# A change to a kernel

A Trainium2 kernel in raw Bass. Each change is traced through the code before it is run; then its result is given, and at the end why.

## The inputs

From the reference program:

~~~python
D_MODEL = 1024
BATCH = 1
SEQ = 128
DEPTH = 4
DEC_BATCH = 1
DEC_SEQ = 512
PAST_LEN = 128
GRID_W = 64
N_MIXERS = 3
N_LAYERS_A = (DEPTH + 2) // 3
N_LAYERS_B = (DEPTH + 1) // 3
N_LAYERS_C = DEPTH // 3
N_MOD = 6
D_FF = 4 * D_MODEL
DEEPNORM_ALPHA = (2.0 * DEPTH) ** 0.25
DEEPNORM_BETA = (8.0 * DEPTH) ** -0.25
LN_EPS = 1e-5
RW_HEAD = 64
RW_HEADS = D_MODEL // RW_HEAD
RW_DECAY_RANK = 64
RW_ICL_RANK = 64
RW_GATE_RANK = 128
RW_GN_EPS = 64e-5
AT_HEAD = 64
AT_HEADS = D_MODEL // AT_HEAD
AT_KV_HEADS = AT_HEADS // 4
Q_BLOCK = 128
ROPE_THETA = 10000.0
DN_HEADS = 8
DN_HEAD_K = D_MODEL // DN_HEADS
DN_HEAD_V = D_MODEL // DN_HEADS
DN_CONV = 3
DN_CHUNK = 64
kernel_name = 'hybrid_dit_rwkv7_gqa_gdn_step'
~~~

The reference program's inputs, by name, type and shape:

~~~text
x_prompt: float32 [1, 128, 1024]
x_sample: float32 [1, 512, 1024]
state_rwkv: float32 [1, 2, 2, 16, 64, 64]
cache_k: float32 [1, 1, 128, 4, 64]
cache_v: float32 [1, 1, 128, 4, 64]
state_delta: float32 [1, 1, 2, 8, 128, 128]
c: float32 [1, 1024]
c_ctx: float32 [1024]
w_mod: float32 [4, 1024, 6144]
b_mod: float32 [4, 6144]
ln_g: float32 [4, 2, 1024]
ln_b: float32 [4, 2, 1024]
w_fc1: float32 [4, 1024, 4096]
w_fc2: float32 [4, 4096, 1024]
rw_mu: float32 [2, 6, 1024]
rw_wrkv: float32 [2, 3, 1024, 1024]
rw_w0: float32 [2, 2, 1024]
rw_w1: float32 [2, 2, 1024, 64]
rw_w2: float32 [2, 2, 64, 1024]
rw_a0: float32 [2, 2, 1024]
rw_a1: float32 [2, 2, 1024, 64]
rw_a2: float32 [2, 2, 64, 1024]
rw_g1: float32 [2, 1024, 128]
rw_g2: float32 [2, 128, 1024]
rw_kk: float32 [2, 1024]
rw_ka: float32 [2, 1024]
rw_rk: float32 [2, 16, 64]
rw_gn_g: float32 [2, 1024]
rw_gn_b: float32 [2, 1024]
rw_wo: float32 [2, 1024, 1024]
at_wqkv: float32 [1, 1024, 1536]
at_qn: float32 [1, 64]
at_kn: float32 [1, 64]
at_wo: float32 [1, 1024, 1024]
dn_win: float32 [1, 1024, 4128]
dn_conv: float32 [1, 3, 3072]
dn_alog: float32 [1, 2, 8]
dn_dtb: float32 [1, 2, 8]
dn_ng: float32 [1, 128]
dn_wo: float32 [1, 1024, 1024]
~~~

## The kernel

This version passes the check below. Parts that the changes do not touch are left out, as marked.

~~~python
from contextlib import ExitStack, contextmanager
import concourse.bass as bass
import numpy as np
from concourse import mybir
F32 = mybir.dt.float32
F32R = mybir.dt.float32r
I32 = mybir.dt.int32
ACT = mybir.ActivationFunctionType
ALU = mybir.AluOpType
AX = mybir.AxisListType
P = 128
D = 1024
DEPTH = 4
NB = D // P
LAT, CTX = 512, 128
# ... lines 16 to 46 left out
V_MU = V_LN + DEPTH * 2 * 2 * NB
V_END = V_MU + RW_LAYERS * 6 * NB
def constant_table():
# ... lines 50 to 56 left out
    t[:, K_MEAN:K_MEAN + P] = 1.0 / D
# ... lines 58 to 98 left out
def buffers(nc):
    with ExitStack() as stack:
        count = [0]
        def sb(name, *shape, dt=F32):
            return stack.enter_context(nc.sbuf_tensor(unique(name), [P, *shape], dt))
        def banks(n):
            return [stack.enter_context(nc.psum_tensor(unique(f"bank{b}"), [P, 512], F32)) for b in range(n)]
# ... lines 106 to 110 left out
def mod_at(layer, piece):
    return (layer * 6 + piece) * NB
def start(nc, g):
    with phase(nc, "loaded", "sig") as s, nc.Block() as block:
# ... lines 115 to 123 left out
            act.wait_ge(s["loaded"], 80)
            nc.scalar.activation(g.silu[:, :, :], g.cond[:, :, :], ACT.Sigmoid).then_inc(s["sig"], 1)
        @block.vector
# ... lines 127 to 137 stand in the diff
        nc.vector.tensor_scalar_add(part, part, 1.0)
def selection_table():
    t = np.zeros((P, 2), np.float32)
# ... lines 141 to 143 left out
def modulation(nc, g, n_slabs):
    slabs = list(range(n_slabs))
    with buffers(nc) as (sb, banks), phase(
            nc, f"w_loaded:{MOD_RING}", "sel_loaded", "padded", "sums_ready", "rows_ready", "cols_ready", "cols_added") as s:
        ring, rows = sb("mod_ring", MOD_RING, NB, NS), sb("mod_rows", 2, NS)
        silu32, sel = sb("silu32", NB, 32), sb("sel", 2)
        bank = banks(4)
        with nc.Block() as block:
            @block.sync
            def _(sp):
                sp.dma_start(sel[:, :], g.d["mod_sel"]).then_inc(s["sel_loaded"], 16)
                for n, slab_n in enumerate(slabs):
                    if n >= MOD_RING:
                        sp.wait_ge(s["sums_ready"], n - MOD_RING + 1)
                    sp.dma_start(ring[:, n % MOD_RING].rearrange("p k n -> p (k n)"),
                                 g.d["w_mod"][slab_n]).then_inc(s["w_loaded"][n % MOD_RING], 16)
            @block.tensor
            def _(pe):
                def columns_of(n):
                    pe.wait_ge(s["rows_ready"], n + 1)
                    if n >= 2:
                        pe.wait_ge(s["cols_added"], n - 1)
                    for m in range(MOD_BLOCKS):
                        last = nc.tensor.matmul(bank[2 + n % 2][:, 2 * m:2 * m + 2], rows[:, n % 2, m * P:(m + 1) * P], sel[:, :],
# ... lines 168 to 171 left out
                for n in range(len(slabs)):
                    pe.wait_ge(s["w_loaded"][n % MOD_RING], 16 * (n // MOD_RING + 1))
                    if n >= 2:
# ... lines 175 to 181 stand in the diff
                        columns_of(n - 1)
                columns_of(len(slabs) - 1)
            @block.scalar
            def _(act):
                for n in range(len(slabs)):
# ... lines 187 to 193 stand in the diff
                dve.wait_ge(s["padded"], 1)
                nc.vector.tensor_copy(silu32[:, :, 0:2], g.silu[:, :, :]).then_inc(s["padded"], 1)
                for n, slab_n in enumerate(slabs):
                    dve.wait_ge(s["cols_ready"], n + 1)
                    here = slice(slab_n * MOD_BLOCKS, (slab_n + 1) * MOD_BLOCKS)
                    for c in range(2):
                        last = nc.vector.tensor_tensor(g.mods[:, here, c:c + 1].rearrange("p n o -> p (n o)"),
# ... lines 201 to 207 stand in the diff
        for c, (hs, xs) in enumerate(((H_LAT, S_LAT), (H_CTX, S_CTX))):
            last = nc.vector.tensor_scalar(g.h[:, b, hs], g.x[:, b, xs], g.mods[:, scale + b, c:c + 1],
                                           g.mods[:, shift + b, c:c + 1], ALU.mult, ALU.add)
        if done is not None:
# ... lines 212 to 220 left out
class Splitter:
    def __init__(self, nc, s, sb, w):
        self.nc, self.s, self.w = nc, s, w
        self.raw = sb("ring", 2, NB, 2 * P)
# ... lines 225 to 229 left out
    def upper(self, act, i, per, n):
        act.wait_ge(self.s["w_loaded"][n % 2], at(i, 8 * per, 16 * (n // 2 + 1)))
        act.wait_ge(self.s["mm_done"], at(i, 2 * per, 2 * n + 2))
        self.nc.scalar.copy(self.hi[:, n % 2], self.raw[:, n % 2]).then_inc(self.s["wh_ready"], 1)
# ... lines 234 to 237 left out
    def product(self, acc, n, m, k, x_hi, x_lo, first, end):
        parts = ((self.hi, x_hi), (self.hi, x_lo), (self.lo, x_hi))
        for q, (wt, x) in enumerate(parts):
            for h in range(2):
                last = self.nc.tensor.matmul(acc[h][:, 0:HALF], wt[:, n % 2, k, m * P:(m + 1) * P],
                                             x[:, k, h * HALF:(h + 1) * HALF], start=first and q == 0, stop=end and q == 2)
# ... lines 244 to 246 left out
def projection(nc, g, w, n_pairs, out=None, keep=None, mix=None, load=None):
# ... lines 248 to 250 left out
    with buffers(nc) as (sb, banks), phase(nc, *names) as s:
        ring = Splitter(nc, s, sb, w)
        x_hi, x_lo = (sb(n, NB, T, dt=F32R) for n in ("src_hi", "src_lo"))
        stage = sb("stage", UNITS, T) if keep is None else None
        src = sb("src", 2, HW) if mix is not None else sb("src", NB, T) if load is not None else None
        bank = banks(8)
        acc = [(bank[2 * u], bank[2 * u + 1]) for u in range(UNITS)]
        def source(b):
            if mix is not None:
                return token_parts(src, b % 2)
            return ((src[:, b, :], slice(0, T)),) if load is not None else token_parts(g.h, b)
        with nc.Block() as block:
            @block.sync
            def _(sp):
                if load is not None:
                    for b in range(NB):
                        sp.dma_start(src[:, b, :], load[b]).then_inc(s["src_loaded"][b], 16)
                        if b == 1:
                            ring.load(sp, 0, PER, 0)
                else:
                    ring.load(sp, 0, PER, 0)
                ring.load(sp, 0, PER, 1)
                with sp.Fori(1, n_pass) as i:
                    for n in range(PER):
                        ring.load(sp, i, PER, n)
            @block.tensor
            def _(pe):
                pe.sem_inc(s["mm_done"], 4)
                with pe.Fori(0, n_pass) as i:
                    for n in range(PER):
                        pe.wait_ge(s["wl_ready"], at(i, PER, n + 3))
                        for m in range(2):
                            u = 2 * n + m
                            pe.wait_ge(s["evacuated"], at(i, UNITS, u + 1))
                            for k in range(NB):
                                if u == 0:
                                    pe.wait_ge(s["src_ready"], k + 1)
                                last = ring.product(acc[u], n, m, k, x_hi, x_lo, k == 0, k == NB - 1)
# ... lines 289 to 358 left out
def mlp(nc, g, w, delta):
# ... lines 360 to 362 left out
    with buffers(nc) as (sb, banks), phase(nc, *names) as s:
        ring = Splitter(nc, s, sb, w)
# ... lines 365 to 367 left out
        bank = banks(8)
# ... lines 369 to 533 left out
        last = nc.tensor.transpose(w.y_bank[h][:, (2 + n) * P:(3 + n) * P], w.x0[h][:, 1, n, :], g.ident)
# ... lines 535 to 614 left out
def low_rank(nc, g, j, low):
    with buffers(nc) as (sb, banks), phase(nc, "loaded", "mixed", "mm_done", "evacuated") as s:
        wt = sb("low_w", 3, NB, P)
        xi = sb("low_x", 2, NB, HW)
        bank = banks(4)
        with nc.Block() as block:
# ... lines 621 to 635 left out
            def _(pe):
                pe.wait_ge(s["loaded"], 16)
                for n in range(3):
# ... lines 639 to 641 left out
                    for k in range(NB):
                        nc.tensor.matmul(bank[2 * (n % 2)][:, :], wt[:, n, k, :], xi[:, n % 2, k, H_LAT],
                                         start=(k == 0), stop=(k == NB - 1))
                        last = nc.tensor.matmul(bank[2 * (n % 2) + 1][:, 0:CTX], wt[:, n, k, :], xi[:, n % 2, k, H_CTX],
# ... lines 646 to 648 left out
            def _(act):
                for n, fn in enumerate((ACT.Tanh, ACT.Copy, ACT.Sigmoid)):
                    act.wait_ge(s["mm_done"], n + 1)
                    nc.scalar.activation(low[:, n, S_LAT], bank[2 * (n % 2)][:, :], fn)
                    nc.scalar.activation(low[:, n, S_CTX], bank[2 * (n % 2) + 1][:, 0:CTX], fn).then_inc(s["evacuated"], 1)
STEPS = NCHUNK
ORDER = (8, 9, 0, 1, 2, 3, 4, 5, 6, 7)
PAIRS = NB
SLOTS = PAIRS * NGROUP
ROWS = P // 2
# ... lines 659 to 665 stand in the diff
NEWTON, ROOT_GUESS = 3, 0x5f3759df
ROOT_LINKS = 2 + 4 * NEWTON
Q = C // 2
# ... lines 669 to 692 left out
def pieces_before(n_slabs):
    count, mod_count, n = {}, {}, 0
    for c in range(-1, PAIRS + 1):
        for q in range(LEVELS_PER_PAIR):
            mod_count[c, q] = n
            n += q in Q_MOD and slab_at(c, q, n_slabs) is not None or q in Q_COLS and bool(columns_at(c, q, n_slabs))
# ... lines 699 to 701 left out
def slab_at(c, q, n_slabs):
    n = c * len(Q_MOD) + Q_MOD.index(q)
    return n if 0 <= c < PAIRS and n < n_slabs else None
def columns_at(c, q, n_slabs):
    first = c * len(Q_MOD) + Q_COLS.index(q) * MOD_GROUP
    return range(first, min(first + MOD_GROUP, n_slabs)) if 0 <= c < PAIRS else ()
def steps_at(e, s, n=None):
    first = s * 2 * C if e else LAT if s == 0 else (s - 1) * 2 * C
    return slice(first, first + 2 * C) if n is None else slice(first + n * C, first + (n + 1) * C)
def both_ways(plain):
    return (plain, plain[:, ::-1])
def rwkv_heads(nc, g, j, low, first_slab, MODS):
    turn, mod_turn = pieces_before(MODS)
    names = ["in_loaded:2", "rk_loaded", "v_turned", "cols_loaded", "coefs", "squared", "k_guess", "k_root", "rate_plus", "scanned",
             "decay_in", "decay_inv", "key_gain", "icl_plus", "keys", "keys_added", "bonus_in",
             "operands", "rt_ready", "kt_ready", "dcol",
             "prod", "masked", "tok_ps", "tok_ready", "lt_ready", "x0_ps", "x0_copied",
# ... lines 719 to 725 stand in the diff
        hcols, half, ka2 = sb("hcols", PAIRS, W_COLS), sb("half", PAIRS, 4), sb("ka2", PAIRS, 2)
        bk, ar = sb("bt_kt", 2, 2, 2, T), sb("at_rt", 2, 2, 2, T)
        ld, gc, eb = sb("ld", 2, T), sb("gc", 2, T), sb("decays", 2, NCHUNK, C + 1)
# ... lines 729 to 733 left out
        dcol = sb("dcol", 2, 2, NCHUNK)
        nk, nkr, nv, nvr = sb("nk", 10), sb("nkr", 10), sb("nv", 10), sb("nvr", 10)
        newton_k, newton_v = sb("newton_k", 2, 10), sb("newton_v", 2, 10)
# ... lines 737 to 743 stand in the diff
        x0 = spare[:, 4096:4352].rearrange("p (w u c) -> p w u c", w=2, u=4)
        lt = spare[:, 4608:5120].rearrange("p (r u c) -> p r u c", r=2, u=4)
        prod_bank, (y_bank, x_bank, xt_bank, c_bank, o_bank, m_bank) = (lambda b: (b[0:2], b[2:8]))(banks(8))
        i64 = table[:, TB_I64:TB_I64 + C]
        rows = [slice(0, C), slice(C, P)]
        col = lambda i, n: hcols[:, i, n:n + 1]
        four = lambda bank: bank[:, 0:4 * Q]
# ... lines 751 to 753 left out
        decay_at = lambda e, first: eb[:, e, :, first:first + C]
# ... lines 755 to 768 left out
        with nc.Block() as block:
            @block.sync
            def _(sp):
                def load(i):
                    sp.dma_start(vv[:, i % 2, 0, :], g.d["rkv"][i + 2 * NB]).then_inc(s["in_loaded"][i % 2], 16)
                    sp.dma_start(hw[:, i % 2, :], g.d["rw_head"][i + j * NB, :, 0:3 * P]).then_inc(s["in_loaded"][i % 2], 16)
                    sp.dma_start(s0[:, i % 2, :], g.d["rw_state"][i + j * NB]).then_inc(s["in_loaded"][i % 2], 16)
# ... lines 776 to 810 stand in the diff
                        load_rk(c + 2)
# ... lines 812 to 818 stand in the diff
            @block.gpsimd
            def _(pool):
                pool.wait_ge(s["cols_loaded"], 32)
# ... lines 822 to 825 left out
                nc.gpsimd.memset(silu32[:, :, :], 0.0).then_inc(s["coefs"], 1)
                pool.wait_ge(s["coefs"], 5)
                nc.gpsimd.tensor_copy(silu32[:, :, 0:2], g.silu[:, :, :]).then_inc(s["coefs"], 1)
# ... lines 829 to 839 left out
                def prologue(i, q):
# ... lines 841 to 844 left out
                    for e, when in enumerate((3, 5)):
                        if q == when:
                            pool.wait_ge(s["m_free"], turn[i - 1, Q_RATE[2 * e + 1]] + 1)
# ... lines 848 to 885 left out
            def _(act):
# ... lines 887 to 889 left out
                def prologue(i, c, q):
                    p = i % 2
                    if q == Q_KSUM:
                        act.wait_ge(s["m_ps"], turn[c, q] + 1)
                        if i >= 1:
                            act.wait_ge(s["k_root"], ROOT_LINKS * i)
                        nc.scalar.activation(nk[:, :], m_bank[:, 0:10], ACT.Identity, bias=g.eps_nrm).then_inc(s["m_free"], 1)
                    for e in range(2):
                        for h in range(2):
                            if q == Q_RATE[2 * e + h]:
                                act.wait_ge(s["m_ps"], turn[c, q] + 1)
# ... lines 901 to 903 left out
                                nc.scalar.activation(out, m_bank[:, 0:HALF], ACT.Tanh, bias=half[:, i, e:e + 1],
                                                     scale=0.5).then_inc(s["m_free"], 1)
                            if q == Q_ICL[2 * e + h]:
                                act.wait_ge(s["m_ps"], turn[c, q] + 1)
                                out = both_ways(bk[:, p, 0, e, :])[e][:, halves[h]]
                                nc.scalar.activation(out, m_bank[:, 0:HALF], ACT.Tanh, bias=half[:, i, 2 + e:3 + e],
                                                     scale=0.5).then_inc(s["m_free"], 1)
                    for e, (when_in, when_inv, when_key) in enumerate(((6, 7, 9), (8, 9, 12))):
# ... lines 912 to 922 left out
                        if q == when_key:
                            act.wait_ge(s["m_free"], turn[c, Q_ICL[2 * e + 1]] + 1)
                            nc.scalar.activation(bk[:, p, 1, e, :], bk[:, p, 0, e, :], ACT.Identity, bias=ka2[:, i, 1:2],
                                                 scale=ka2[:, i, 0:1]).then_inc(s["key_gain"], 1)
                    for h in range(2):
                        if q == Q_GATE[h]:
                            act.wait_ge(s["m_ps"], turn[c, q] + 1)
                            if i >= 2:
                                act.wait_ge(s["y_done"], i - 1)
                            nc.scalar.copy(gate[:, p, halves[h]], m_bank[:, 0:HALF]).then_inc(s["m_free"], 1)
                def epilogue(i, c, q):
                    for h in range(2):
                        if q == Q_CENTRE[h]:
                            act.wait_ge(s["m_ps"], turn[c, q] + 1)
                            if i >= 1:
                                act.wait_ge(s["y_stored"], 16 * i)
                            nc.scalar.activation(sq[:, halves[h]], m_bank[:, 0:HALF], ACT.Square)
                            nc.scalar.copy(cent[:, halves[h]], m_bank[:, 0:HALF]).then_inc(s["m_free"], 1)
                    if q == Q_VSUM:
                        act.wait_ge(s["m_ps"], turn[c, q] + 1)
                        if i >= 1:
                            act.wait_ge(s["v_root"], ROOT_LINKS * i)
                        nc.scalar.activation(nv[:, :], m_bank[:, 0:10], ACT.Identity, bias=g.eps_gn,
                                             scale=1.0 / C).then_inc(s["m_free"], 1)
# ... lines 947 to 949 left out
                for t, level, c, q in positions():
                    if inverts(t):
                        if level < LEVELS - 1:
                            act.wait_ge(s["x_ps"], (LEVELS - 1) * t + level + 1)
                            nc.scalar.copy(flat(xx[:, level % 2, 0, :, :]), four(x_bank)).then_inc(s["x_copied"], 1)
                            act.wait_ge(s["xt_ps"], LEVELS * t + level + 1)
                            last = nc.scalar.copy(flat(xx[:, level % 2, 1, :, :]), four(xt_bank))
# ... lines 957 to 960 left out
                        else:
                            act.wait_ge(s["xt_ps"], LEVELS * t + level + 1)
                            nc.scalar.copy(tt[:, t % 2, :, Q:C], four(xt_bank).rearrange("p (u c) -> p u c", u=4)
                                           ).then_inc(s["xt_copied"], 1)
                    if level == 0 and chains(t - 1):
# ... lines 966 to 970 left out
                        for e in range(2):
                            out = both_ways(oo[:, e, :])[e][:, steps_at(e, sg)]
                            last = nc.scalar.copy(out.rearrange("p (n c) -> p n c", n=2),
                                                  o_bank[:, 0:4 * C].rearrange("p (n e c) -> p n e c", n=2, e=2)[:, :, e, :])
                        last.then_inc(s["o_out"], 1)
                    if level in (1, 2) and prepares(t):
                        n = t + 1
                        act.wait_ge(s["tok_ps"], 2 * n + level)
                        if n >= 3:
                            act.wait_ge(s["o_ps"], n - 2)
# ... lines 981 to 987 stand in the diff
                        epilogue(c - 1, c, q)
                    if q == LEVELS_PER_PAIR - 1 and c + 2 < PAIRS:
                        square(c + 2)
            @block.tensor
            def _(pe):
                pe.wait_ge(s["coefs"], 6)
                pe.wait_ge(s["cols_loaded"], 32)
                def products(n, m):
# ... lines 996 to 1004 left out
                    for e in range(2):
                        at_ = steps_at(e, sg, m)
                        for left in range(2):
                            for hr in rows:
# ... lines 1009 to 1012 left out
                def tokens(n, m):
# ... lines 1014 to 1016 left out
                    for e in range(2):
                        at_ = steps_at(e, sg, m)
                        v = vv[:, p, e, :]
                        for q, src in enumerate((bk[:, p, 1, e, :], v, bk[:, p, 0, e, :])):
                            for hr in rows:
# ... lines 1022 to 1106 left out
                def outputs_before(n, m):
# ... lines 1108 to 1111 left out
                    for e in range(2):
                        for hr in rows:
# ... lines 1114 to 1117 left out
                    if before is not None:
                        for e in range(2):
                            for hr in rows:
                                nc.tensor.matmul(o_bank[hr, m * P + e * C:m * P + (e + 1) * C], before[hr, e * C:(e + 1) * C],
                                                 ar[hr, p, 1, e, at_[e]], start=False, stop=False, skip_group_check=True)
                def chain_s(n, m):
                    pe.wait_ge(s["sa_out"], 2 * n + m + 1)
                    if (2 * n + m + 1) % (2 * NGROUP):
                        for e in range(2):
                            for hr in rows:
# ... lines 1128 to 1131 left out
                        for e in range(2):
                            for hr in rows:
# ... lines 1134 to 1137 left out
                def outputs_after(n, m):
                    for e in range(2):
                        for hr in rows:
# ... lines 1141 to 1145 left out
                def sums_of(src):
                    for b in range(T // P):
                        last = nc.tensor.matmul(m_bank[:, 2 * b:2 * b + 2], src[:, b * P:(b + 1) * P],
                                                g.const[:, K_BO:K_BO + P:C], start=True, stop=True)
                    return last
                def spread(wide, h):
                    for n, b in enumerate(range(3 * h, 3 + 2 * h)):
                        last = nc.tensor.matmul(m_bank[:, n * P:(n + 1) * P],
                                                wide[:, 2 * b:2 * b + 2, :].rearrange("p h c -> p (h c)"), g.ident, start=True, stop=True)
                    return last
                def prologue(i, c, q):
                    p = i % 2
                    if q == Q_KSUM:
                        pe.wait_ge(s["m_free"], turn[c, q])
                        pe.wait_ge(s["squared"], i + 1)
                        pe.wait_ge(s["in_loaded"][p], 48 * (i // 2 + 1))
                        sums_of(sq).then_inc(s["m_ps"], 1)
                    for m, when in enumerate((Q_RATE, Q_ICL)):
                        for e in range(2):
                            for h in range(2):
                                if q == when[2 * e + h]:
                                    er = rows[e]
                                    pe.wait_ge(s["m_free"], turn[c, q])
                                    nc.tensor.matmul(m_bank[:, 0:HALF], hw[er, p, m * P:(m + 1) * P], low[er, m, halves[h]],
                                                     start=True, stop=True).then_inc(s["m_ps"], 1)
                    for h in range(2):
                        if q == Q_KNORM[h]:
                            pe.wait_ge(s["m_free"], turn[c, q])
                            pe.wait_ge(s["k_root"], ROOT_LINKS * (i + 1))
                            spread(wide, h).then_inc(s["m_ps"], 1)
                        if q == Q_BONUS[h]:
                            pe.wait_ge(s["m_free"], turn[c, q])
                            pe.wait_ge(s["bonus_in"], i + 1)
                            nc.tensor.matmul(m_bank[:, 0:HALF], g.mask(K_BO), bs[:, halves[h]], start=True,
                                             stop=True).then_inc(s["m_ps"], 1)
                        if q == Q_GATE[h]:
                            pe.wait_ge(s["m_free"], turn[c, q])
                            nc.tensor.matmul(m_bank[:, 0:HALF], hw[:, p, 2 * P:3 * P], low[:, 2, halves[h]], start=True,
                                             stop=True).then_inc(s["m_ps"], 1)
                def epilogue(i, c, q):
                    for h in range(2):
                        if q == Q_CENTRE[h]:
                            pe.wait_ge(s["m_free"], turn[c, q])
                            pe.wait_ge(s["o_sum"], i + 1)
                            nc.tensor.matmul(m_bank[:, 0:HALF], table[:, TB_CEN:TB_CEN + P], o_sum[:, halves[h]], start=True,
                                             stop=True).then_inc(s["m_ps"], 1)
                        if q == Q_VNORM[h]:
                            pe.wait_ge(s["m_free"], turn[c, q])
                            pe.wait_ge(s["v_root"], ROOT_LINKS * (i + 1))
                            spread(wide, h).then_inc(s["m_ps"], 1)
                    if q == Q_VSUM:
                        pe.wait_ge(s["m_free"], turn[c, q])
                        sums_of(sq).then_inc(s["m_ps"], 1)
# ... lines 1199 to 1208 stand in the diff
                        for n in range(len(columns_at(c, q, MODS)) * MOD_BLOCKS):
                            last = nc.tensor.matmul(m_bank[:, 2 * n:2 * n + 2],
                                                    mod_rows[:, n // MOD_BLOCKS, n % MOD_BLOCKS * P:(n % MOD_BLOCKS + 1) * P],
                                                    table[:, TB_SEL:TB_SEL + 2], start=True, stop=True)
                        last.then_inc(s["m_ps"], 1)
# ... lines 1214 to 1250 left out
            def _(dve):
# ... lines 1252 to 1266 left out
                def next_state(k):
# ... lines 1268 to 1279 left out
                    if before is not None:
# ... lines 1281 to 1293 left out
                def prologue(i, c, q):
                    p = i % 2
                    if q == Q_KSUM:
                        dve.wait_ge(s["m_free"], turn[c, q] + 1)
                        guess(nkr, nk, s["k_guess"], i)
                    r, k, v = rk[:, 0, :], rk[:, 1, :], vv[:, p, 0, :]
                    for e, (when_scan, when_at, when_plus, when_key, when_bt) in enumerate(((4, 8, 10, 11, 12), (6, 13, 14, 15, 18))):
# ... lines 1301 to 1306 left out
                        if q == when_at:
                            dve.wait_ge(s["decay_in"], 2 * i + e + 1)
                            dve.wait_ge(s["m_free"], turn[c, Q_KNORM[1]] + 1)
# ... lines 1310 to 1323 left out
                    for h in range(2):
                        if q == Q_KNORM[h]:
                            dve.wait_ge(s["m_ps"], turn[c, q] + 1)
                            b = blocks_at[h]
                            nc.vector.scalar_tensor_tensor(kk[:, b], k[:, b], col(i, W_KK), m_bank[:, 0:b.stop - b.start],
                                                           ALU.mult, ALU.mult).then_inc(s["m_free"], 1)
                        if q == Q_BONUS[h]:
                            dve.wait_ge(s["m_ps"], turn[c, q] + 1)
                            if i >= 2:
                                dve.wait_ge(s["y_biased"], i - 1)
                            nc.vector.tensor_tensor(bon[:, p, halves[h]], m_bank[:, 0:HALF], v[:, halves[h]],
                                                    ALU.mult).then_inc(s["m_free"], 1)
# ... lines 1336 to 1342 left out
                def epilogue(i, c, q):
# ... lines 1344 to 1347 left out
                    for h in range(2):
                        if q == Q_VNORM[h]:
                            dve.wait_ge(s["m_ps"], turn[c, q] + 1)
                            b = blocks_at[h]
                            nc.vector.scalar_tensor_tensor(cent[:, b], cent[:, b], col(i, W_GG), m_bank[:, 0:b.stop - b.start],
                                                           ALU.mult, ALU.mult).then_inc(s["m_free"], 1)
                    if q == Q_VSUM:
                        dve.wait_ge(s["m_free"], turn[c, q] + 1)
                        guess(nvr, nv, s["v_guess"], i)
                    if q == 18:
                        dve.wait_ge(s["m_free"], turn[c, Q_VNORM[1]] + 1)
# ... lines 1359 to 1363 left out
                for t, level, c, q in positions():
# ... lines 1365 to 1387 left out
                    if q in Q_COLS and columns_at(c, q, MODS):
                        dve.wait_ge(s["m_ps"], mod_turn[c, q] + 1)
                        slabs = columns_at(c, q, MODS)
                        here = slice((first_slab + slabs[0]) * MOD_BLOCKS, (first_slab + slabs[-1] + 1) * MOD_BLOCKS)
                        for cc in range(2):
                            last = nc.vector.tensor_tensor(g.mods[:, here, cc:cc + 1].rearrange("p n o -> p (n o)"),
                                                           m_bank[:, cc:2 * len(slabs) * MOD_BLOCKS:2], g.bmod[:, here], ALU.add)
                        last.then_inc(s["m_free"], 1)
# ... lines 1396 to 1398 left out
                        prologue(c + 1, c, q)
                    if level == LEVELS - 1 and chains(t):
                        next_state(2 * (t - 1) + 1)
# ... lines 1402 to 1408 stand in the diff
def sums_by(k):
    pair, step = divmod(k, 2 * NGROUP)
    return pair * (2 * NGROUP - 2) + step
# ... lines 1412 to 1418 left out
def normed_rotated(nc, g):
    NQK = 10
    names = ["passed", "const", "loaded:2", "squares", "sums", "root", "normed", "swapped", "link", "link_first", "done", "stored:2", "cache"]
    with buffers(nc) as (sb, banks), phase(nc, *names) as s:
# ... lines 1423 to 1425 left out
        bank = banks(8)
        ss = [(bank[2 * b], bank[2 * b + 1]) for b in range(2)]
        sw = [(bank[4 + 2 * b], bank[5 + 2 * b]) for b in range(2)]
# ... lines 1429 to 1636 left out
R_END = 3 * TT + 2 * NCHUNK
# ... lines 1638 to 1640 left out
def delta_gates(nc, g):
# ... lines 1642 to 1644 left out
    with buffers(nc) as (sb, banks), phase(nc, *names) as s:
# ... lines 1646 to 1648 left out
        rows = sb("rows", R_END)
# ... lines 1650 to 1652 left out
        bank = banks(4)
        pairs = lambda r0: rows[H8, r0:r0 + TT].rearrange("p (u e c) -> p u e c", u=NCHUNK, e=2)
        with nc.Block() as block:
            @block.sync
            def _(sp):
# ... lines 1658 to 1667 left out
                sp.dma_start(g.d["dn_rows"], rows[H8, :]).then_inc(s["stored"], 16)
# ... lines 1669 to 1686 left out
            def _(act):
                act.wait_ge(s["mm_done"], 1)
                nc.scalar.copy(raw[0:4 * DN_HEADS, S_LAT], bank[0][0:4 * DN_HEADS, :])
                nc.scalar.copy(raw[0:4 * DN_HEADS, S_CTX], bank[1][0:4 * DN_HEADS, 0:CTX]).then_inc(s["out"], 1)
# ... lines 1691 to 1697 left out
                nc.scalar.activation(rows[H8, R_EG:R_EG + TT], rows[H8, R_G:R_G + TT], ACT.Exp).then_inc(s["decays"], 1)
# ... lines 1699 to 1702 left out
                for n in range(4):
                    act.wait_ge(s["cols_ps"], n + 1)
                    nc.scalar.copy(cols[:, :, n * NCHUNK:(n + 1) * NCHUNK].rearrange("p h u -> p u h"),
                                   bank[2 + n % 2][:, 0:NCHUNK * DN_HEADS].rearrange("p (u h) -> p u h", h=DN_HEADS)).then_inc(s["cols_out"], 2)
            @block.vector
            def _(dve):
# ... lines 1709 to 1730 left out
                nc.vector.tensor_tensor(ed[H8, :].rearrange("p (n c) -> p n c", c=C),
                                        rows[H8, R_G:R_G + TT].rearrange("p (n c) -> p n c", c=C)[:, :, C - 1:C]
                                        .to_broadcast([DN_HEADS, 2 * NCHUNK, C]),
                                        rows[H8, R_G:R_G + TT].rearrange("p (n c) -> p n c", c=C), ALU.subtract).then_inc(s["sums"], 1)
# ... lines 1735 to 1772 left out
def delta_heads(nc, g):
# ... lines 1774 to 1781 left out
    with buffers(nc) as (sb, banks), phase(nc, *names) as s:
# ... lines 1783 to 1786 left out
        kr, vr = sb("k_rev", 4, 2, 2 * C), sb("v_rev", 2, 2, 2 * C)
# ... lines 1788 to 1801 left out
        rows = [slice(0, C), slice(C, P)]
# ... lines 1803 to 1813 left out
        def keys(n, hh, m, e):
# ... lines 1815 to 1817 left out
            first = natural(0, sg).start + m * C
# ... lines 1819 to 1829 left out
        with nc.Block() as block:
# ... lines 1831 to 1898 left out
            def _(pool):
# ... lines 1900 to 1917 left out
                def turn_keys(n):
# ... lines 1919 to 1923 left out
                    nc.gpsimd.tensor_copy(kr[:, n % 4, :, :], kn[:, i % 2, :, natural(1, sg)][:, :, ::-1]).then_inc(s["k_turned"], 1)
# ... lines 1925 to 1980 left out
            def _(act):
# ... lines 1982 to 2055 left out
                for t, level, c, q in positions():
                    if inverts(t):
                        if level < LEVELS - 1:
                            act.wait_ge(s["x_ps"], (LEVELS - 1) * t + level + 1)
                            nc.scalar.copy(flat(xx[:, level % 2, 0, :, :]), four(x_bank)).then_inc(s["x_copied"], 1)
# ... lines 2061 to 2103 left out
            def _(pe):
                pe.wait_ge(s["consts"], 32)
                def token_values(n):
# ... lines 2107 to 2109 left out
                    for m in range(2):
                        for e in range(2):
                            first = natural(0, sg).start + m * C
# ... lines 2113 to 2494 left out
def program(nc, d, layers=DEPTH):
    g = Global()
    g.d = d
    with buffers(nc) as (sb, _):
        g.x, g.const, g.vec = sb("x", NB, T), sb("const", K_END), sb("vec", V_END)
        g.mods = sb("mods", DEPTH * 6 * NB, 2)
# ... lines 2501 to 2503 left out
        g.bmod, g.cond, g.silu = sb("bmod", DEPTH * 6 * NB), sb("cond", NB, 2), sb("silu", NB, 2)
        start(nc, g)
        modulation(nc, g, MOD_FIRST)
        first_modulate(nc, g)
        for layer in range(layers):
            kind, j = layer % 3, layer // 3
            with buffers(nc) as (sb2, _):
                if kind == 0:
# ... lines 2512 to 2519 left out
                    rwkv_heads(nc, g, j, low, MOD_FIRST, DEPTH * MOD_STEPS - MOD_FIRST if layer == 0 else 0)
# ... lines 2521 to 2530 left out
            with buffers(nc) as (sb2, _):
                delta = sb2("delta", NB, T)
                projection(nc, g, wo, 4, keep=delta, load=d["mixed"])
                norm(nc, g, delta, layer, 0, mod_at(layer, 2), (mod_at(layer, 4), mod_at(layer, 3)))
                mlp(nc, g, d["w_mlp"][layer * 32:layer * 32 + 32], delta)
                nxt = (mod_at(layer + 1, 1), mod_at(layer + 1, 0)) if layer + 1 < layers else None
                norm(nc, g, delta, layer, 1, mod_at(layer, 5), nxt)
def weight_slabs(w, per=2 * P):
    k, n = w.shape
    w = w.reshape(k // D, NB, P, n // per, per)
    return np.ascontiguousarray(w.transpose(3, 0, 2, 1, 4)).reshape(-1, P, NB * per)
# ... lines 2542 to 2546 left out
def rwkv_layout(a):
    n_j = a["rw_wrkv"].shape[0]
    slabs = [weight_slabs(a["rw_wrkv"][j, n]) for j in range(n_j) for n in range(3)]
    low, head, state = [], [], []
    for j in range(n_j):
        for w in (a["rw_w1"][j], a["rw_a1"][j]):
            low.append(weight_slabs(w.transpose(1, 0, 2).reshape(D, P), P)[0])
        low.append(weight_slabs(a["rw_g1"][j], P)[0])
        mats = [m.reshape(P, D) for m in (a["rw_w2"][j], a["rw_a2"][j], a["rw_g2"][j])]
        cols = [a["rw_w0"][j, 0], a["rw_w0"][j, 1], a["rw_a0"][j, 0], a["rw_a0"][j, 1], a["rw_kk"][j],
                a["rw_ka"][j], a["rw_rk"][j].reshape(D), a["rw_gn_g"][j], a["rw_gn_b"][j]]
        for b in range(NB):
            f = slice(b * P, (b + 1) * P)
            head.append(np.concatenate([m[:, f] for m in mats] + [c[f][:, None] for c in cols], axis=1))
        st = a["state_rwkv"][0, j].transpose(1, 3, 0, 2).reshape(NB, P, 2 * C)
        state.append(st)
    return (np.concatenate(slabs), np.stack(low), np.stack(head), np.concatenate(state),
            np.concatenate([weight_slabs(a["rw_wo"][j]) for j in range(n_j)]))
def arrays_of(a):
    d = {}
    x = np.concatenate([a["x_sample"][0], a["x_prompt"][0]], axis=0)
# ... lines 2568 to 2571 left out
    mu = [columns(a["rw_mu"][j]) for j in range(RW_LAYERS)]
    ln = np.stack([a["ln_g"], a["ln_b"]], axis=2)
    d["vectors"] = np.concatenate([columns(ln)] + mu, axis=1)
# ... lines 2575 to 2581 stand in the diff
    d["w_mlp"] = np.concatenate([fc1, fc2], axis=2).reshape(DEPTH * 32, P, -1)
    attention_layout(a, d)
    delta_layout(a, d)
    return {n: np.ascontiguousarray(v) for n, v in d.items()}
def attention_layout(a, d):
    d["at_wqkv"] = weight_slabs(a["at_wqkv"][0])
    d["at_wo"] = weight_slabs(a["at_wo"][0])
# ... lines 2589 to 2592 left out
def delta_layout(a, d):
    w = a["dn_win"][0]
    gates = 4 * D
    d["dn_win"] = weight_slabs(w[:, :gates])
    d["dn_wgate"] = weight_slabs(w[:, gates:], 4 * DN_HEADS)[0]
    d["dn_wo"] = weight_slabs(a["dn_wo"][0])
    d["dn_small"] = np.concatenate([a["dn_alog"][0].T, a["dn_dtb"][0].T], axis=1)
    taps = a["dn_conv"][0].reshape(3, 3, DN_HEADS, P).transpose(2, 3, 1, 0).reshape(DN_HEADS, P, 9)
    gain = np.broadcast_to(a["dn_ng"][0][None, :, None], (DN_HEADS, P, 1))
    head = np.concatenate([taps, gain], axis=2).reshape(DN_HEADS // 2, 2, P, 10)
# ... lines 2603 to 2637 left out
def kernel(**inputs):
# ... lines 2639 to 2645 left out
    y = r["y_out"].reshape(D, T).T
# ... lines 2647 to 2650 left out
    return tuple(np.ascontiguousarray(o) for o in out)
~~~

## The check

Each version is built for the chip and then run in the instruction-level simulator with its race detector on. The run must end, and the outputs must be finite and agree with the reference within bounds. A version can fail by a data race, a semaphore race, a deadlock, NaN or inf, wrong values, a read of memory that it has not written, or a refusal by the build. The simulator fills memory that was never written with NaN and refuses most reads of bytes that still belong to an earlier tile.

## Change 1, to the kernel above

~~~diff
--- before.py
+++ after.py
@@ -127,11 +127,11 @@
         def _(dve):
             dve.wait_ge(s["sig"], 1)
             nc.vector.tensor_tensor(g.silu[:, :, :], g.silu[:, :, :], g.cond[:, :, :], ALU.mult)
-NS = 512
+NS = 256
 MOD_STEPS = 6 * D // NS
 MOD_BLOCKS = NS // P
 MOD_RING = 3
-MOD_FIRST = DEPTH * MOD_STEPS
+MOD_FIRST = 2 * D // NS
 def scales_plus_one(nc, g, pieces):
     for layer, piece in pieces:
         part = g.mods[:, mod_at(layer, piece):mod_at(layer, piece) + NB, :]
@@ -175,7 +175,7 @@
                         pe.wait_ge(s["rows_ready"], n - 1)
                     for k in range(NB):
                         kr = slice(32 * (k % 4), 32 * (k % 4) + 32)
-                        last = nc.tensor.matmul(bank[n % 2][kr, :], silu32[:, k, :], ring[:, n % MOD_RING, k, :], start=(k < 4),
+                        last = nc.tensor.matmul(bank[n % 2][kr, 0:NS], silu32[:, k, :], ring[:, n % MOD_RING, k, :], start=(k < 4),
                                                 stop=(k >= 4))
                     last.then_inc(s["sums_ready"], 1)
                     if n >= 1:
@@ -187,7 +187,7 @@
                     act.wait_ge(s["sums_ready"], n + 1)
                     if n >= 2:
                         act.wait_ge(s["cols_ready"], n - 1)
-                    nc.scalar.copy(rows[:, n % 2, :], bank[n % 2][:, :]).then_inc(s["rows_ready"], 1)
+                    nc.scalar.copy(rows[:, n % 2, :], bank[n % 2][:, 0:NS]).then_inc(s["rows_ready"], 1)
             @block.vector
             def _(dve):
                 nc.vector.memset(silu32[:, :, :], 0.0).then_inc(s["padded"], 1)
@@ -201,7 +201,7 @@
                                                        bank[2 + n % 2][:, c:2 * MOD_BLOCKS:2], g.bmod[:, here], ALU.add)
                     last.then_inc(s["cols_added"], 1)
                 dve.wait_ge(s["cols_added"], len(slabs))
-                scales_plus_one(nc, g, [(layer, piece) for layer in range(DEPTH) for piece in (1, 4)])
+                scales_plus_one(nc, g, [(0, 1)])
 def modulate_blocks(dve, nc, g, ready, scale, shift, done=None):
     for b in range(NB):
         ready(b)
@@ -659,7 +659,7 @@
 Q_KSUM, Q_RATE, Q_KNORM, Q_ICL = 0, (1, 2, 3, 4), (5, 6), (7, 8, 10, 11)
 Q_CENTRE, Q_VSUM, Q_VNORM = (12, 13), 14, (16, 17)
 Q_BONUS, Q_GATE = (18, 19), (22, 23)
-Q_MOD, Q_COLS, MOD_GROUP = (1, 4, 7, 12, 15, 18), (9, 21), 3
+Q_MOD, Q_COLS, MOD_GROUP = tuple(range(0, 24, 2)), (11, 23), 6
 PROLOGUE_Q = {Q_KSUM, *Q_RATE, *Q_KNORM, *Q_ICL, *Q_BONUS, *Q_GATE}
 EPILOGUE_Q = {*Q_CENTRE, Q_VSUM, *Q_VNORM}
 LEVELS_PER_PAIR = LEVELS * NGROUP
@@ -719,7 +719,7 @@
              "y_ps", "y_ready", "x_ps", "xt_ps", "x_copied", "xt_copied",
              "chain_x", "x_out", "chain_sa", "sa_out", "chain_s", "s_sum", "s_ready", "o_ps", "o_out",
              "o_sum", "v_guess", "v_root", "y_biased", "y_done", "y_stored", "state_stored:2",
-             "m_ps", "m_free", "mod_loaded"]
+             "m_ps", "m_free", "mod_loaded:2"]
     with buffers(nc) as (sb, banks), phase(nc, *names) as s:
         rk, vv = sb("r_k", 2, T), sb("v_both", 2, 2, T)
         hw, s0, sout = sb("head_w", 2, 3 * P), sb("s0", 2, 2 * C), sb("sout", 2, 2 * C)
@@ -737,7 +737,7 @@
         wide = sb("wide", 10, C)
         table, silu32 = sb("table", TB_END), sb("silu32", NB, 32)
         if MODS:
-            mod_slab, mod_rows = sb("mod_slab", NB, NS), sb("cond_rows", MOD_GROUP, NS)
+            mod_slab, mod_rows = sb("mod_slab", 2, NB, NS), sb("cond_rows", MOD_GROUP, NS)
         spare = g.h[:, :, :].rearrange("p b t -> p (b t)")
         pm = spare[:, 0:3072].rearrange("p (r n c) -> p r n c", r=3, n=2)
         xx = spare[:, 3072:3584].rearrange("p (r w u c) -> p r w u c", r=2, w=2, u=4)
@@ -776,35 +776,32 @@
                 def load_rk(i):
                     for m in range(2):
                         sp.dma_start(rk[:, m, :], g.d["rkv"][i + m * NB]).then_inc(s["rk_loaded"], 16)
-                def load_mod(c, q):
-                    n = slab_at(c, q, MODS)
-                    if n is not None:
-                        if n:
-                            sp.wait_ge(s["m_ps"], mod_turn[(n - 1) // len(Q_MOD), Q_MOD[(n - 1) % len(Q_MOD)]] + 1)
-                        sp.dma_start(mod_slab[:, :, :].rearrange("p k n -> p (k n)"),
-                                     g.d["w_mod"][first_slab + n]).then_inc(s["mod_loaded"], 16)
+                def load_mods(c, first, last):
+                    for n in range(c * len(Q_MOD) + first, min(c * len(Q_MOD) + last, MODS)):
+                        if n >= 2:
+                            sp.wait_ge(s["m_ps"], mod_turn[(n - 2) // len(Q_MOD), Q_MOD[(n - 2) % len(Q_MOD)]] + 1)
+                        sp.dma_start(mod_slab[:, n % 2, :, :].rearrange("p k n -> p (k n)"),
+                                     g.d["w_mod"][first_slab + n]).then_inc(s["mod_loaded"][n % 2], 16)
                 sp.dma_start(hcols[:, :, :], g.d["rw_head"][j * NB:(j + 1) * NB, :, 3 * P:W_END].rearrange("n p c -> p n c")
                              ).then_inc(s["cols_loaded"], 16)
                 sp.dma_start(table[:, :], g.d["rw_table"]).then_inc(s["cols_loaded"], 16)
                 load_rk(0)
                 load(0)
                 load(1)
-                load_mod(0, Q_MOD[0])
+                load_mods(0, 0, 2)
                 sp.wait_ge(s["bonus_in"], 1)
                 sp.wait_ge(s["rt_ready"], 2)
                 load_rk(1)
                 for c in range(PAIRS + 1):
-                    load_mod(c, Q_MOD[1])
-                    load_mod(c, Q_MOD[2])
+                    load_mods(c, 2, 6)
                     if c < PAIRS:
                         sp.wait_ge(s["s_ready"], states_by(2 * NGROUP * c + 1))
                         sp.dma_start(g.d["rw_state_out"][c + j * NB], sout[:, c % 2, :]).then_inc(s["state_stored"][c % 2], 16)
-                    load_mod(c, Q_MOD[3])
-                    load_mod(c, Q_MOD[4])
+                    load_mods(c, 6, 10)
                     if c + 2 < PAIRS:
                         sp.wait_ge(s["tok_ps"], 2 * NGROUP * (c + 1))
                         load(c + 2)
-                    load_mod(c, Q_MOD[5])
+                    load_mods(c, 10, 11)
                     if c + 2 < PAIRS:
                         sp.wait_ge(s["bonus_in"], c + 2)
                         sp.wait_ge(s["rt_ready"], 2 * c + 4)
@@ -812,7 +809,7 @@
                     if c >= 1:
                         sp.wait_ge(s["y_done"], c)
                         sp.dma_start(g.d["mixed"][c - 1], cent[:, :]).then_inc(s["y_stored"], 16)
-                    load_mod(c + 1, Q_MOD[0])
+                    load_mods(c, 11, 14)
                 for p in range(2):
                     sp.wait_ge(s["state_stored"][p], 16 * PAIRS // 2)
                 sp.wait_ge(s["y_stored"], 16 * PAIRS)
@@ -981,7 +978,7 @@
                         nc.scalar.copy(tok[:, n % 3, level - 1, :], prod_bank[level - 1][:, 0:6 * C]).then_inc(s["tok_ready"], 1)
                     if q in Q_MOD and slab_at(c, q, MODS) is not None:
                         act.wait_ge(s["m_ps"], mod_turn[c, q] + 1)
-                        nc.scalar.copy(mod_rows[:, Q_MOD.index(q) % MOD_GROUP, :], m_bank[:, :]).then_inc(s["m_free"], 1)
+                        nc.scalar.copy(mod_rows[:, Q_MOD.index(q) % MOD_GROUP, :], m_bank[:, 0:NS]).then_inc(s["m_free"], 1)
                     if c + 1 < PAIRS:
                         prologue(c + 1, c, q)
                     if c >= 1:
@@ -1199,10 +1196,10 @@
                 def modulation_piece(c, q):
                     if q in Q_MOD and slab_at(c, q, MODS) is not None:
                         pe.wait_ge(s["m_free"], mod_turn[c, q])
-                        pe.wait_ge(s["mod_loaded"], 16 * (slab_at(c, q, MODS) + 1))
+                        pe.wait_ge(s["mod_loaded"][slab_at(c, q, MODS) % 2], 16 * (slab_at(c, q, MODS) // 2 + 1))
                         for k in range(NB):
                             kr = slice(32 * (k % 4), 32 * (k % 4) + 32)
-                            last = nc.tensor.matmul(m_bank[kr, :], silu32[:, k, :], mod_slab[:, k, :], start=(k < 4), stop=(k >= 4))
+                            last = nc.tensor.matmul(m_bank[kr, 0:NS], silu32[:, k, :], mod_slab[:, slab_at(c, q, MODS) % 2, k, :], start=(k < 4), stop=(k >= 4))
                         last.then_inc(s["m_ps"], 1)
                     if q in Q_COLS and columns_at(c, q, MODS):
                         pe.wait_ge(s["m_free"], mod_turn[c, q])
@@ -1402,7 +1399,7 @@
                 if MODS:
                     dve.wait_ge(s["m_free"], mod_turn[PAIRS - 1, Q_COLS[0]] + 1)
                     scales_plus_one(nc, g, [(layer, piece) for layer in range(DEPTH) for piece in (1, 4)
-                                            if (layer * 6 + piece) * 2 >= first_slab])
+                                            if (layer * 6 + piece) * (D // NS) >= first_slab])
 def states_by(k):
     pair, step = divmod(k, 2 * NGROUP)
     return pair * (2 * NGROUP - 1) + min(step + 1, 2 * NGROUP - 1)
@@ -2575,7 +2572,7 @@
     d["b_mod_t"] = columns(a["b_mod"])
     cond = np.stack([a["c"][0], a["c_ctx"]], axis=0)
     d["cond_t"] = cond.reshape(2, NB, P).transpose(2, 1, 0)
-    d["w_mod"] = np.concatenate([weight_slabs(w, 512) for w in a["w_mod"]])
+    d["w_mod"] = np.concatenate([weight_slabs(w, NS) for w in a["w_mod"]])
     d["rw_wrkv"], d["rw_low"], d["rw_head"], d["rw_state"], d["rw_wo"] = rwkv_layout(a)
     fc1 = np.stack([weight_slabs(w) for w in a["w_fc1"]]).reshape(DEPTH, 4, 4, P, -1)
     fc2 = np.stack([weight_slabs(w) for w in a["w_fc2"]]).reshape(DEPTH, 4, 4, P, -1).transpose(0, 2, 1, 3, 4)
~~~

### Trace

1. Hunks, in order.
   - NS becomes 256, so MOD_STEPS = 24, MOD_BLOCKS = 2 and MOD_FIRST = 2*1024/256 = 8.
   - `modulation`, PE: the output is cut to `bank[n % 2][kr, 0:NS]`.
   - `modulation`, ACT: the copy to `rows` reads `0:NS`.
   - `modulation`, DVE: the plus-one covers only (0, 1).
   - Q_MOD = 0,2,...,22, Q_COLS = (11, 23), MOD_GROUP = 6.
   - `mod_loaded` becomes two semaphores.
   - `mod_slab` is `[2, NB, NS]`, `mod_rows` is `[6, NS]`.
   - The SP loader becomes `load_mods`, at new places.
   - ACT copies `m_bank[:, 0:NS]`.
   - PE waits per slot and writes `m_bank[kr, 0:NS]`.
   - The final filter uses D // NS; the host lays out `w_mod` by NS.

2. Front phase. `modulation(nc, g, MOD_FIRST)` runs n = 0..7. Each slab is 8*256 = 2048 floats per partition. `weight_slabs(w, NS)` gives [24, P, 2048] per layer, 96 in all, matching `ring[:, n % 3]`. `here` for n = 0 is blocks 0:2, for n = 4 blocks 8:10, for n = 7 blocks 14:16. The DVE input `c:2 * MOD_BLOCKS:2` has two columns, equal to `here`. PSUM columns 0:256 are written in four quadrants (k = 0..3 start, k = 4..7 add) and exactly 0:256 are read, so no unwritten bytes enter `rows`. The wait `cols_added >= 8` is reached.

3. Are all parts of `g.mods` written before use? Pieces 0 and 1 of layer 0 are blocks 0:16, exactly the eight slabs, and piece 1 receives its plus-one. The first modulation needs a scale and a shift; its body is left out. The printed later readers, `norm(..., mod_at(layer, 2), ...)`, come after `rwkv_heads`, which produces the remainder. The final filter is (layer*6+piece)*4 >= 8: (0,1) gives 4 and is skipped, (0,4) gives 16 and is taken, as are all later ones. No scale is raised twice or missed.

4. Slab schedule in layer 0: MODS = 96 - 8 = 88; the twelve pieces per pair over eight pairs hold 96. Pair 0 has slabs 0..11 at q = 0..22. Pair 3 has 36..47. Pair 7 has 84..87 at q = 0, 2, 4, 6, and later indices return None. Columns at (0,11) cover slabs 0..5, all copied by q = 10; (0,23) covers 6..11, copied by q = 22. (7,11) covers 84..87, and (7,23) is range(90, 88), empty. So the last columns piece is (7,11), and `mod_turn[PAIRS - 1, Q_COLS[0]] + 1` names it. For MODS = 0 in the later RWKV layer every piece is empty.

5. Turn counting. `pieces_before` adds at most one modulation piece per q, since Q_MOD is even and Q_COLS is odd. Each piece increments `m_ps` once and `m_free` once. At a q with two pieces, such as q = 0 with Q_KSUM, `mod_turn` comes before the count for `turn`; ACT has the modulation copy before `prologue`, and DVE has its columns before `prologue`. PE waits `m_free >= mod_turn[c, q]` before writing, so increments from ACT and DVE form a chain, with no two at once in one turn. Left-out lines hold the `count` update; its form does not depend on the changed constants beyond `n`.

6. `mod_rows` reuse: slot `Q_MOD.index(q) % 6`, so q = 12 overwrites slot 0 that the q = 11 columns read. ACT first waits `m_ps >= mod_turn[c, 12] + 1`, above the count of the q = 11 piece. The Trainium skill (TensorE: Matmul & The Clock Gate) states that MATMULs complete in program order, so those reads are over. In the other direction PE waits `m_free >= mod_turn[c, 11]`, past the ACT copy of q = 10. Columns n = 0..11 use PSUM columns 0:24, and DVE reads twelve per cc into twelve blocks. Closed.

7. Slab slots. Slab n goes to slot n % 2 after `m_ps` passes slab n - 2's piece; PE waits `16 * (n // 2 + 1)` on that slot's semaphore. Slab 0: 16 on [0]; slab 1: 16 on [1]; slab 2: 32 on [0], issued after slab 0's matmuls; slab 87: 16*44 = 704 on [1]. Can two DMAs in flight fill one count? Slab n's matmul required its full count before slab n + 2 could be issued, which respects the warning in the Trainium skill (DMA: Bandwidth & Descriptors) about sharing a semaphore between transfers in flight.

8. Loader coverage. Before the loop: slabs 0, 1. In turn c: indices 2..5, 6..9, 10, then 11, 12, 13, the last two being indices 0 and 1 of pair c + 1. No slab is missed or repeated. At c = 7 the bound 88 stops after 86, 87; at c = 8 the ranges are empty.

9. Can SP hold back a slab that PE needs to satisfy SP's own wait? The first wait, `s_ready >= states_by(10c + 1)`, needs the second state of pair c. `next_state(2 * (t - 1) + 1)` at the last level puts it near q = 9, given five levels per group. PE needs indices up to 4 or 5 (q = 8, 10), already loaded. The `tok_ps >= 10*(c+1)` wait needs the last tokens of pair c, group 5c+4, prepared at t = 5c+3, about q = 16, 17. Indices through 9 (q = 18) are loaded by then. Index 9 itself waits only on index 7's piece at q = 14.

10. The tighter place is index 11, used at q = 22. It now follows `bonus_in >= c+2`, `rt_ready >= 2c+4` and `y_done >= c`. `bonus_in` feeds PE at q = 18, so it comes earlier. The ACT gate at q = 22 for pair c+1 waits `y_done >= i - 1`, which is c, so `y_done` cannot depend on that gate. The DVE epilogue has its work at q == 18, but the line of the `y_done` increment is left out, as is that of `rt_ready`; the printed operand steps end at q = 18. Nothing printed ties either to PE's q = 22 piece. `y_stored` is an increment here, not a wait. Then indices 12 and 13 wait on q = 20 and q = 22 pieces, already served.

11. Two pieces in one q at level 0 (q = 0, 10) make PE's second piece wait for ACT's copy in that same q, after ACT's `x_ps`, `xt_ps` and output copies. The order of those PE calls against `modulation_piece` is left out, so this stays a small open risk of a hang. At other levels the old sets paired pieces too (q = 1, 4, 7, 12, 18), though with MODS = 0 none ran.

12. Space: `mod_slab` is 16,384 bytes and `mod_rows` 6,144, both allocated only now that MODS > 0, so 22.5 KB are added per partition in this phase. Too many buffers are left out to form a total. The printed large ones (x and h about 40 KB, `bk` and `ar` 40 KB, `vv` 10 KB, decay buffers about 15 KB) leave room on a 208 KiB budget without settling it.

13. Operands and initialisation: `silu32` is zeroed and filled by Pool, and PE waits `coefs >= 6`; `table` is behind `cols_loaded >= 32`. The matmul has K = 128, M = 32, N = 256 within one bank. PSUM is read by ACT and DVE only. The final plus-one waits on `m_free` of the last columns, after which every slab's columns are complete.

14. Weighing. No printed line gives a race, a wrong index or an unwritten read. The riskiest new access is the DMA into `mod_slab[:, n % 2]`, closed by `sp.wait_ge(s["m_ps"], mod_turn[...(n - 2)...] + 1)`. Residual risks, in order: a hang through unseen producers around q = 20..22 or the level-0 order, then space. The forecast is a pass.

Verdict before the run: it passes the check (chance of passing: 79 in 100).

### Result

The version passed the check. It also gave the right result on a Trainium2 chip.

## Why change 1 passed

A near version read memory that it had not written, or went out of bounds:

~~~text
RuntimeError: Attempt to read data for sbuf tensor mods_4 (id: 9) accessed memory that's uninitialized
~~~

From that version to this one:

~~~diff
--- before.py
+++ after.py
@@ -202,5 +202,5 @@
                     last.then_inc(s["cols_added"], 1)
                 dve.wait_ge(s["cols_added"], len(slabs))
-                scales_plus_one(nc, g, [(layer, piece) for layer in range(DEPTH) for piece in (1, 4)])
+                scales_plus_one(nc, g, [(0, 1)])
 def modulate_blocks(dve, nc, g, ready, scale, shift, done=None):
     for b in range(NB):
@@ -1400,5 +1400,5 @@
                     dve.wait_ge(s["m_free"], mod_turn[PAIRS - 1, Q_COLS[0]] + 1)
                     scales_plus_one(nc, g, [(layer, piece) for layer in range(DEPTH) for piece in (1, 4)
-                                            if (layer * 6 + piece) * 2 >= first_slab])
+                                            if (layer * 6 + piece) * (D // NS) >= first_slab])
 def states_by(k):
     pair, step = divmod(k, 2 * NGROUP)
~~~

The change moves most of the modulation out of `modulation`: `MOD_FIRST = 2 * D // NS` is 8, so that phase fills only blocks 0:16 of `g.mods`, pieces 0 and 1 of layer 0. The other 88 slabs are filled inside `rwkv_heads`. The easiest break is the read-modify-write in `scales_plus_one`, `nc.vector.tensor_scalar_add(part, part, 1.0)`.

The near version still called it at the end of `modulation` for pieces 1 and 4 of every layer. Only (0, 1) had been written, so (0, 4), at blocks 32:40, would be the first unwritten operand. The message, an uninitialized read of `mods_4`, fits that; the exact instruction is likely, as the message names none. The list `[(0, 1)]` prevents it. The rule comes from the message and the stated check: bytes must be written before they are read.

The other differing line is inert at these sizes. With `first_slab` 8, `* 2` gives 2 for (0, 1) and 8 for (0, 4); `* (D // NS)` gives 4 and 16. Both skip the first and keep the rest. Those pieces are raised after the wait on `mod_turn[PAIRS - 1, Q_COLS[0]] + 1`, the last columns piece, at (7, 11).

On a chip the near version's early sums would later be overwritten by the column adds, so its values are likely right (not run).

The trace in hindsight. Step 3 decided it: eight slabs are blocks 0:16, only piece 1 gets its early plus-one, and the late filter skips (0, 1) and takes (0, 4) and all later ones. Step 4 supports it: 88 slabs end at (7, 11). Step 14 ranked the slab DMA as the riskiest access, while the near run broke on the plus-one.

Steps 5, 10 and 11 rested partly on left-out lines (`pieces_before`, the `y_done` and `rt_ready` increments, the order of the PE calls), and step 9 on assumed positions. The result settles the doubts about a hang, and step 12's doubt about space, since the build fitted.

To carry over. When a change defers part of a buffer's writes to a later phase, list every in-place update of that buffer in the early phase and check that it touches only the part already written, and that each deferred part is updated once after its last write.
